# A change to a kernel

A Trainium2 kernel in Tile. Each change is traced through the code before it is run; then its result is given, and at the end why.

## The inputs

From the reference program:

~~~python
D_MODEL = 2048
BATCH = 1
SEQ = 256
DEPTH = 1
D_MIX = D_MODEL
HEAD_DIM = 128
N_Q_HEADS = 8
N_KV_HEADS = 2
GROUP = N_Q_HEADS // N_KV_HEADS
ATTN_W = N_Q_HEADS * HEAD_DIM
LRU_W = D_MIX - ATTN_W
LRU_BLOCKS = 8
LRU_BW = LRU_W // LRU_BLOCKS
LRU_C = 8.0
CONV_W = 4
CONV_LEFT = 2
D_FF = 5632
PLE_DIM = 256
GRID_W = 64
ROPE_THETA = 10000.0
AXIS_DIM = HEAD_DIM // 2
Q_BLOCK = 128
EPS = 1e-6
IN_COLS = ATTN_W + 2 * N_KV_HEADS * HEAD_DIM + 2 * LRU_W
kernel_name = "hymba_style_bidir_attn_rglru_macaron_layer"
_drawn_inputs = setup_inputs
def setup_inputs(seed: int = 0) -> dict:
    key = jax.random.key(seed)
    ks = jax.random.split(key, 32)
    f32 = jnp.float32
    def w(k, shape, fan_in, gain=1.0):
        return jax.random.normal(k, shape, f32) * (gain * fan_in ** -0.5)
    def gain(k, shape):
        return jnp.ones(shape, f32) + 0.01 * jax.random.normal(k, shape, f32)
    a0 = jax.random.uniform(ks[20], (DEPTH, 2, LRU_W), f32, 0.9, 0.999)
    sg = a0 ** (1.0 / LRU_C)
    lam = jnp.log(sg) - jnp.log1p(-sg)
    return {
        "x": jax.random.normal(ks[0], (BATCH, SEQ, D_MODEL), f32),
        "p": jax.random.normal(ks[1], (DEPTH, BATCH, SEQ, PLE_DIM), f32),
        "norm_ffn1": gain(ks[2], (DEPTH, D_MODEL)),
        "w1_ffn1": w(ks[3], (DEPTH, D_MODEL, D_FF), D_MODEL),
        "w3_ffn1": w(ks[4], (DEPTH, D_MODEL, D_FF), D_MODEL),
        "w2_ffn1": w(ks[5], (DEPTH, D_FF, D_MODEL), D_FF),
        "norm_mix": gain(ks[6], (DEPTH, D_MODEL)),
        "w_in": w(ks[7], (DEPTH, D_MODEL, IN_COLS), D_MODEL),
        "q_norm": gain(ks[8], (DEPTH, HEAD_DIM)),
        "k_norm": gain(ks[9], (DEPTH, HEAD_DIM)),
        "conv_w": w(ks[10], (DEPTH, CONV_W, LRU_W), CONV_W),
        "conv_b": 0.01 * jax.random.normal(ks[11], (DEPTH, LRU_W), f32),
        "lru_wa": w(ks[12], (DEPTH, 2, LRU_BLOCKS, LRU_BW, LRU_BW), LRU_BW),
        "lru_ba": 0.01 * jax.random.normal(ks[13], (DEPTH, 2, LRU_BLOCKS, LRU_BW), f32),
        "lru_wi": w(ks[14], (DEPTH, 2, LRU_BLOCKS, LRU_BW, LRU_BW), LRU_BW),
        "lru_bi": 0.01 * jax.random.normal(ks[15], (DEPTH, 2, LRU_BLOCKS, LRU_BW), f32),
        "lru_lambda": lam,
        "w_out": w(ks[16], (DEPTH, D_MIX, D_MODEL), D_MIX),
        "norm_ffn2": gain(ks[17], (DEPTH, D_MODEL)),
        "w1_ffn2": w(ks[18], (DEPTH, D_MODEL, D_FF), D_MODEL),
        "w3_ffn2": w(ks[19], (DEPTH, D_MODEL, D_FF), D_MODEL),
        "w2_ffn2": w(ks[21], (DEPTH, D_FF, D_MODEL), D_FF),
        "norm_ple": gain(ks[22], (DEPTH, D_MODEL)),
        "w_ple_gate": w(ks[23], (DEPTH, D_MODEL, D_MODEL), D_MODEL),
        "w_ple_proj": w(ks[24], (DEPTH, PLE_DIM, D_MODEL), PLE_DIM),
        "norm_final": gain(ks[25], (D_MODEL,)),
    }
def setup_inputs(seed=0):
    import zlib
    import numpy as np
    out = dict(_drawn_inputs(seed))
    spreads = {}
    factors = {'norm_ffn1': 8.0,
     'norm_mix': 8.0,
     'q_norm': 35.146,
     'k_norm': 35.557,
     'lru_ba': 64.0,
     'lru_bi': 49.407,
     'norm_ffn2': 200.0,
     'norm_ple': 200.0,
     'norm_final': 161.505,
     'p': 29.903,
     'conv_b': 8.0,
     'w_ple_gate': 46.456,
     'w_ple_proj': 29.737}
    for name, (base, spread) in spreads.items():
        noise = np.random.default_rng([zlib.crc32(name.encode()), seed]).standard_normal(out[name].shape)
        drawn = base * np.exp(spread * noise) if base else spread * noise
        out[name] = __import__('jax').numpy.asarray(drawn.astype(out[name].dtype))
    for name, factor in factors.items():
        out[name] = (out[name] * factor).astype(out[name].dtype)
    return out
~~~

## The kernel

This version passes the check below.

~~~python
import math
from contextlib import contextmanager
import numpy as np
import concourse.bass as bass
import concourse.tile as tile
from concourse import mybir
from concourse.masks import make_identity
from concourse._compat import with_exitstack
F32 = mybir.dt.float32
F32R = mybir.dt.float32r
AF = mybir.ActivationFunctionType
ALU = mybir.AluOpType
AX = mybir.AxisListType
PSUM = bass.MemoryType.PSUM
P = 128
D = 2048
S = 256
NH = S // P
FF = 5632
C = 512
NKD = D // P
NFC = FF // C
EPS = 1e-6
HD = 128
GRID_W = 64
THETA = 10000.0
O_G1, O_GM, O_G2, O_GP = 0, 16, 32, 48
O_BA, O_BI, O_LAM, O_CW, O_CB = 64, 80, 96, 112, 144
N_PAR = 152
@with_exitstack
def hymba_layer(ctx, tc, xT, x, pT, w1a, w3a, w2a, win, lruw, wout, w1b, w3b, w2b,
                wgate, wple, par, qkg, rope, gfin, out):
    nc = tc.nc
    const = ctx.enter_context(tc.tile_pool(name="const", bufs=1))
    wraw = ctx.enter_context(tc.tile_pool(name="wraw", bufs=3))
    wspl = ctx.enter_context(tc.tile_pool(name="wspl", bufs=4))
    act = ctx.enter_context(tc.tile_pool(name="act", bufs=4))
    mid = ctx.enter_context(tc.tile_pool(name="mid", bufs=19))
    tok = ctx.enter_context(tc.tile_pool(name="tok", bufs=7))
    sml = ctx.enter_context(tc.tile_pool(name="sml", bufs=4))
    acc = ctx.enter_context(tc.tile_pool(name="acc", bufs=5, space=PSUM))
    trp = ctx.enter_context(tc.tile_pool(name="trp", bufs=3, space=PSUM))
    def f32(ap):
        return ap.bitcast(F32)
    def flat(ap):
        return ap.rearrange("p a b -> p (a b)")
    def split(src, hi, lo):
        nc.scalar.copy(hi, src)
        nc.vector.tensor_tensor(lo, src, f32(hi), op=ALU.subtract)
    def split_gain(src, gain, hi, lo):
        nc.scalar.activation(hi, src, AF.Copy, scale=gain)
        nc.vector.scalar_tensor_tensor(lo, src, gain, f32(hi), op0=ALU.mult, op1=ALU.subtract)
    def wtiles(src, nk, step=4):
        step = min(step, nk)
        raw = wraw.tile([P, 4, C], F32, tag="raw", name="raw")
        for j in range(0, nk, step):
            nc.sync.dma_start(raw[:, j:j + step, :], src[:, j * C:(j + step) * C].rearrange(
                "p (k n) -> p k n", n=C))
        got = []
        for j in range(0, nk, 2):
            hi = wspl.tile([P, 2, C], F32R, tag="whi", name="whi")
            lo = wspl.tile([P, 2, C], F32R, tag="wlo", name="wlo")
            for i in range(0, 2, min(step, 2)):
                e = i + min(step, 2)
                split(raw[:, j + i:j + e, :], hi[:, i:e, :], lo[:, i:e, :])
            got += [(hi[:, 0, :], lo[:, 0, :]), (hi[:, 1, :], lo[:, 1, :])]
        return got
    @contextmanager
    def later(n):
        at = tc.cur_priority
        tc.cur_priority = at + n
        yield
        tc.cur_priority = at
    def mm3(ps, ah, al, wh, wl, first, last):
        nc.tensor.matmul(ps, lhsT=ah, rhs=wh, start=first, stop=False)
        nc.tensor.matmul(ps, lhsT=ah, rhs=wl, start=False, stop=False)
        nc.tensor.matmul(ps, lhsT=al, rhs=wh, start=False, stop=last)
    def proj(aT, srcs, nk=4, steps=(4, 4, 4, 4)):
        ps = [acc.tile([P, C], F32, tag="acc", name="acc") for _ in range(NH)]
        n = len(srcs)
        for g in range(n):
            if callable(aT[g]):
                aT[g] = aT[g]()
            hi, lo = aT[g]
            ws = wtiles(srcs[g], nk, steps[g % 4])
            for k in range(nk):
                for h in range(NH):
                    cols = slice(h * P, (h + 1) * P)
                    mm3(ps[h], hi[:, k, cols], lo[:, k, cols], *ws[k],
                        first=(g == 0 and k == 0), last=(g == n - 1 and k == nk - 1))
        return ps
    def act_pair(pool, tag):
        return (pool.tile([P, 4, S], F32R, tag=f"{tag}", name=f"{tag}_hi"),
                pool.tile([P, 4, S], F32R, tag=f"{tag}", name=f"{tag}_lo"))
    def act_pair2(tag):
        return (act.tile([P, 4, S], F32R, tag=f"{tag}_hi", name=f"{tag}_hi"),
                act.tile([P, 4, S], F32R, tag=f"{tag}_lo", name=f"{tag}_lo"))
    par_sb = const.tile([P, N_PAR], F32, name="par_sb")
    def first_act(g):
        def make():
            xr = mid.tile([P, 4, S], F32, tag="mid", name="xr")
            step = 2 if g == 0 else 4
            hi, lo = act_pair2("aT")
            for k in range(0, 4, step):
                nc.sync.dma_start(flat(xr[:, k:k + step, :]), xT[g, :, k * S:(k + step) * S])
                if g == 0 and k == 0:
                    nc.sync.dma_start(par_sb, par)
            for k in range(4):
                split_gain(xr[:, k, :], par_sb[:, O_G1 + 4 * g + k:O_G1 + 4 * g + k + 1],
                           hi[:, k, :], lo[:, k, :])
            return hi, lo
        return make
    a1 = [first_act(g) for g in range(4)]
    x_sb = const.tile([P, NH, D], F32, name="x_sb")
    ident = const.tile([P, P], F32, name="ident")
    make_identity(nc, ident)
    mhalf = const.tile([P, 8], F32, name="mhalf")
    nc.gpsimd.memset(mhalf, -0.5)
    def rsqrt(dst, ssum, n, width):
        v = sml.tile([P, 8], F32, tag="rs_v", name="rs_v")[:, :width]
        nc.vector.tensor_scalar(v, ssum, 1.0 / n, EPS, op0=ALU.mult, op1=ALU.add)
        nc.gpsimd.tensor_tensor(dst, v, mhalf[:, :width], op=ALU.pow)
    def square_sum(dst, src):
        junk = tok.tile([P, C], F32, tag="tok", name="junk")
        nc.scalar.activation(junk, src, AF.Square, accum_out=dst)
    def new_ssq():
        return sml.tile([P, NH, 4], F32, tag="ssq", name="ssq", bufs=2)
    def inv_rms(ssq):
        s = sml.tile([P, NH], F32, tag="ssum", name="ssum", bufs=2)
        nc.vector.reduce_sum(s, ssq, axis=AX.X)
        r = sml.tile([P, NH], F32, tag="inv", name="inv", bufs=2)
        rsqrt(r, s, D, NH)
        return r
    def transpose_into(blocks, evac):
        for b in range(2):
            ps = trp.tile([P, 2, S], F32, tag="tr", name="tr")
            for j in range(2):
                for h in range(NH):
                    nc.tensor.transpose(ps[:, j, h * P:(h + 1) * P],
                                        blocks[h][:, (2 * b + j) * P:(2 * b + j + 1) * P], ident)
            evac(b, ps)
    def residual(ps, n, scale):
        for h in range(NH):
            xs = x_sb[:, h, n * C:(n + 1) * C]
            nc.vector.scalar_tensor_tensor(xs, ps[h], scale, xs, op0=ALU.mult, op1=ALU.add)
    def next_act(n, gain_at, ssq):
        hi, lo = act_pair2("aT")
        def evac(b, ps):
            for j in range(2):
                k = 2 * b + j
                at = gain_at + 4 * n + k
                split_gain(ps[:, j, :], par_sb[:, at:at + 1], hi[:, k, :], lo[:, k, :])
        blocks = [x_sb[:, h, n * C:(n + 1) * C] for h in range(NH)]
        transpose_into(blocks, evac)
        for h in range(NH):
            square_sum(ssq[:, h, n:n + 1], blocks[h])
        return hi, lo
    def ffn(aT, norm, w1, w3, w2, gain_at, steps):
        r = None
        for part, (c0, c1) in enumerate(((0, 6), (6, NFC))):
            hT = []
            for c in range(c0, c1):
                pg = proj(aT, [w1[c, g] for g in range(4)], steps=steps if c == 0 else (4, 4, 4, 4))
                if r is None:
                    r = norm()
                sg = []
                for h in range(NH):
                    s = tok.tile([P, C], F32, tag="tok", name="sg")
                    nc.scalar.activation(s, pg[h], AF.Silu, scale=r[:, h:h + 1])
                    sg.append(s)
                pu = proj(aT, [w3[c, g] for g in range(4)])
                hs = []
                for h in range(NH):
                    t = tok.tile([P, C], F32, tag="tok", name="hs")
                    nc.vector.scalar_tensor_tensor(t, pu[h], r[:, h:h + 1], sg[h],
                                                   op0=ALU.mult, op1=ALU.mult)
                    hs.append(t)
                hi, lo = act_pair(mid, "mid")
                transpose_into(hs, lambda b, ps: split(
                    ps, hi[:, 2 * b:2 * b + 2, :], lo[:, 2 * b:2 * b + 2, :]))
                hT.append((hi, lo))
            done = part == 1
            nxt = []
            ssq = new_ssq() if done else None
            for n in range(4):
                ps = proj(hT, [w2[n, g] for g in range(c0, c1)])
                residual(ps, n, 0.5)
                if done:
                    nxt.append(next_act(n, gain_at, ssq))
        return nxt, inv_rms(ssq)
    def first_norm():
        for h in range(NH):
            nc.sync.dma_start(x_sb[:, h, :], x[h * P:(h + 1) * P, :])
        ssq = new_ssq()
        for h in range(NH):
            for n in range(4):
                square_sum(ssq[:, h, n:n + 1], x_sb[:, h, n * C:(n + 1) * C])
        return inv_rms(ssq)
    am, rm = ffn(a1, first_norm, w1a, w3a, w2a, O_GM, (1, 2, 4, 4))
    early = tc.cur_priority
    tc.cur_priority = early - 2000
    qkg_sb = tok.tile([P, C], F32, tag="tok", name="qkg_sb").rearrange("p (a d) -> p a d", d=HD)
    nc.sync.dma_start(qkg_sb, qkg.rearrange("p (a d) -> p a d", d=HD))
    rope_sb = tok.tile([P, C], F32, tag="tok", name="rope_sb")
    nc.sync.dma_start(rope_sb, rope)
    rope_sb = rope_sb.rearrange("p (a h d) -> p a h d", a=2, d=HD)
    tabs = const.tile([P, 2, 2, NH, HD], F32, name="tabs")
    for m in range(2):
        for t in range(2):
            for h in range(NH):
                nc.vector.tensor_mul(tabs[:, m, t, h, :], rope_sb[:, t, h, :], qkg_sb[:, 2 * m + t, :])
    cneg = const.tile([P, 16], F32, name="cneg")
    lam = par_sb[:, O_LAM:O_LAM + 16]
    t0 = sml.tile([P, 16], F32, tag="l0", name="l0", bufs=1)
    t1 = sml.tile([P, 16], F32, tag="l1", name="l1", bufs=1)
    t2 = sml.tile([P, 16], F32, tag="l2", name="l2", bufs=1)
    neg = sml.tile([P, 16], F32, tag="l3", name="l3", bufs=1)
    nc.vector.tensor_scalar(neg, lam, -1.0, None, op0=ALU.mult)
    nc.vector.tensor_tensor(t0, lam, neg, op=ALU.min)
    nc.scalar.activation(t0, t0, AF.Exp)
    nc.vector.tensor_scalar(t1, t0, 2.0, None, op0=ALU.add)
    nc.vector.reciprocal(t1, t1)
    nc.vector.tensor_mul(t0, t0, t1)
    nc.vector.tensor_mul(t1, t0, t0)
    nc.vector.tensor_scalar(t2, t1, 1.0 / 17, 1.0 / 15, op0=ALU.mult, op1=ALU.add)
    for k in (13, 11, 9, 7, 5, 3, 1):
        nc.vector.tensor_mul(t2, t2, t1)
        nc.vector.tensor_scalar(t2, t2, 1.0 / k, None, op0=ALU.add)
    nc.vector.tensor_mul(t2, t2, t0)
    nc.vector.tensor_scalar(neg, neg, 0.0, None, op0=ALU.max)
    nc.vector.scalar_tensor_tensor(t2, t2, 2.0, neg, op0=ALU.mult, op1=ALU.add)
    nc.vector.tensor_scalar(cneg, t2, -8.0, None, op0=ALU.mult)
    chalf = const.tile([P, 16], F32, name="chalf")
    nc.vector.tensor_scalar(chalf, t2, 4.0, None, op0=ALU.mult)
    tc.cur_priority = early
    def mtile(name):
        return mid.tile([P, 4, S], F32, tag="mid", name=name)
    uc, ucs = [], []
    for g in range(2):
        pu = proj(am, [win[3 + g, k] for k in range(4)])
        us = []
        for h in range(NH):
            t = tok.tile([P, C], F32, tag="tok", name="us")
            nc.scalar.activation(t, pu[h], AF.Copy, scale=rm[:, h:h + 1])
            us.append(t)
        u = mtile("uc")
        def conv(b, ps, u=u, g=g):
            for j in range(2):
                k = 2 * b + j
                blk = 4 * g + k
                def w(tap):
                    at = O_CW + 8 * tap + blk
                    return par_sb[:, at:at + 1]
                o, i = u[:, k, :], ps[:, j, :]
                nc.scalar.activation(o, i, AF.Identity, scale=w(2),
                                     bias=par_sb[:, O_CB + blk:O_CB + blk + 1])
                for tap, so, si in ((0, slice(2, S), slice(0, S - 2)),
                                    (1, slice(1, S), slice(0, S - 1)),
                                    (3, slice(0, S - 1), slice(1, S))):
                    nc.vector.scalar_tensor_tensor(o[:, so], i[:, si], w(tap), o[:, so],
                                                   op0=ALU.mult, op1=ALU.add)
        transpose_into(us, conv)
        hi, lo = act_pair(mid, "mid")
        split(u, hi, lo)
        uc.append(u)
        ucs.append((hi, lo))
    hsum = [None, None]
    def gates(d):
        raw = wraw.tile([P, 4, C], F32, tag="raw", name="raw")
        nc.sync.dma_start(raw, lruw[d].rearrange("p (k n) -> p k n", n=C))
        ws = []
        for m in range(2):
            hi = mid.tile([P, 2, C], F32R, tag="mid", name="gw_hi")
            lo = mid.tile([P, 2, C], F32R, tag="mid", name="gw_lo")
            split(raw[:, 2 * m:2 * m + 2, :], hi, lo)
            ws.append((hi, lo))
        made = []
        for g in range(2):
            hi, lo = ucs[g]
            for m in range(2):
                o = mtile("gate")
                wh, wl = ws[m][0][:, g, :], ws[m][1][:, g, :]
                for b in range(2):
                    ps = trp.tile([P, 2, S], F32, tag="tr", name="tr")
                    for j in range(2):
                        k = 2 * b + j
                        wc = slice(k * P, (k + 1) * P)
                        mm3(ps[:, j, :], wh[:, wc], wl[:, wc], hi[:, k, :], lo[:, k, :], True, True)
                    for j in range(2):
                        k = 2 * b + j
                        at = (O_BA, O_BI)[m] + 8 * d + 4 * g + k
                        nc.scalar.activation(o[:, k, :], ps[:, j, :], AF.Sigmoid,
                                             bias=par_sb[:, at:at + 1])
                made.append(o)
        for g in range(2):
            t, i = made[2 * g:2 * g + 2]
            a = mtile("a")
            for k in range(4):
                at = 8 * d + 4 * g + k
                nc.scalar.activation(a[:, k, :], t[:, k, :], AF.Exp, scale=cneg[:, at:at + 1])
                nc.scalar.activation(t[:, k, :], t[:, k, :], AF.Tanh, scale=chalf[:, at:at + 1])
            made.append(a)
        for g in range(2):
            t, i = made[2 * g:2 * g + 2]
            a = made[4 + g]
            nc.scalar.activation(flat(t), flat(t), AF.Sqrt)
            nc.gpsimd.tensor_tensor(flat(i), flat(i), flat(uc[g]), op=ALU.mult)
            nc.vector.scalar_tensor_tensor(flat(t), flat(a), 1.0, flat(t), op0=ALU.add, op1=ALU.mult)
            nc.vector.tensor_mul(flat(t), flat(t), flat(i))
            for k in range(4):
                rev = slice(None, None, -1) if d else slice(None)
                nc.vector.tensor_tensor_scan(i[:, k, rev], a[:, k, rev], t[:, k, rev], 0.0,
                                             op0=ALU.mult, op1=ALU.add)
            if d:
                nc.gpsimd.tensor_tensor(flat(i), flat(i), flat(hsum[g]), op=ALU.add)
            hsum[g] = i
    with later(100):
        gates(0)
    with later(220):
        gates(1)
    def head_rms(src, nh, half):
        ss = sml.tile([P, 4], F32, tag="qss", name="qss")[:, :nh]
        junk = tok.tile([P, C], F32, tag="tok", name="junk")
        for i in range(nh):
            nc.scalar.activation(junk[:, i * HD:(i + 1) * HD], src[:, i * HD:(i + 1) * HD],
                                 AF.Square, accum_out=ss[:, i:i + 1])
        rs = sml.tile([P, 4], F32, tag="qrs", name="qrs")[:, :nh]
        rsqrt(rs, ss, HD, nh)
        return rs
    def rotate(src, nh, half, m):
        sv = src.rearrange("p (h d) -> p h d", d=HD)
        w = nh * HD
        sq = tok.tile([P, C], F32, tag="tok", name="sq")[:, :w].rearrange("p (h d) -> p h d", d=HD)
        cb = tabs[:, m, 0, half, :].unsqueeze(1).broadcast_to([P, nh, HD])
        sb = tabs[:, m, 1, half, :].unsqueeze(1).broadcast_to([P, nh, HD])
        for e in range(2):
            nc.vector.tensor_tensor(sq[:, :, e::2], sv[:, :, 1 - e::2], sb[:, :, e::2], op=ALU.mult)
        nc.vector.tensor_tensor(sv, sv, cb, op=ALU.mult)
        nc.vector.tensor_tensor(sv, sv, sq, op=ALU.add)
        return src
    kv = []
    pkv = proj(am, [win[2, k] for k in range(4)])
    kro = []
    for h in range(NH):
        t = tok.tile([P, C], F32, tag="kv", name="kv", bufs=2)
        nc.scalar.activation(t, pkv[h], AF.Copy, scale=rm[:, h:h + 1])
        kv.append(t)
        rs = head_rms(t[:, 0:2 * HD], 2, h)
        for j in range(2):
            nc.vector.tensor_scalar(t[:, j * HD:(j + 1) * HD], t[:, j * HD:(j + 1) * HD],
                                    rs[:, j:j + 1], None, op0=ALU.mult)
        kro.append(rotate(t[:, 0:2 * HD], 2, h, 1))
    kT = mtile("kT")[:, 0:2, :]
    ps = trp.tile([P, 2, S], F32, tag="tr", name="tr")
    for j in range(2):
        for h in range(NH):
            nc.tensor.transpose(ps[:, j, h * P:(h + 1) * P], kro[h][:, j * P:(j + 1) * P], ident)
    nc.scalar.copy(kT, ps)
    scale = 1.0 / math.sqrt(HD)
    mixT = []
    for qc in range(2):
        pq = proj(am, [win[qc, k] for k in range(4)])
        qro, qsc = [], []
        for h in range(NH):
            t = tok.tile([P, C], F32, tag="tok", name="qs")
            nc.scalar.activation(t, pq[h], AF.Copy, scale=rm[:, h:h + 1])
            rs = head_rms(t, 4, h)
            qs = sml.tile([P, 4], F32, tag="qsc", name="qsc")
            nc.vector.tensor_scalar(qs, rs, scale, None, op0=ALU.mult)
            qsc.append(qs)
            qro.append(rotate(t, 4, h, 0))
        qT = mtile("qT")
        transpose_into(qro, lambda b, ps: nc.scalar.copy(qT[:, 2 * b:2 * b + 2, :], ps))
        hi, lo = act_pair(mid, "mid")
        for hp in range(2):
            pn = []
            for h in range(NH):
                ps = trp.tile([P, 2, S], F32, tag="tr", name="tr")
                for j in range(2):
                    nc.tensor.matmul(ps[:, j, :], lhsT=qT[:, 2 * hp + j, h * P:(h + 1) * P],
                                     rhs=kT[:, qc, :], start=True, stop=True)
                st = sml.tile([P, 4, 2], F32, tag="st", name="st")
                nc.vector.reduce_max(st[:, 0, :], ps, axis=AX.X)
                hq = qsc[h][:, 2 * hp:2 * hp + 2]
                nc.vector.scalar_tensor_tensor(st[:, 1, :], st[:, 0, :], -1.0, hq,
                                               op0=ALU.mult, op1=ALU.mult)
                pt = tok.tile([P, C], F32, tag="tok", name="pt").rearrange("p (j s) -> p j s", s=S)
                for j in range(2):
                    nc.scalar.activation(pt[:, j, :], ps[:, j, :], AF.Exp, scale=hq[:, j:j + 1],
                                         bias=st[:, 1, j:j + 1], accum_out=st[:, 2, j:j + 1])
                nc.vector.reciprocal(st[:, 3, :], st[:, 2, :])
                for j in range(2):
                    nc.vector.tensor_scalar(pt[:, j, :], pt[:, j, :], st[:, 3, j:j + 1], None,
                                            op0=ALU.mult)
                pn.append(pt)
            po = trp.tile([P, 2, S], F32, tag="tr", name="po")
            for j in range(2):
                ps = trp.tile([P, 2, S], F32, tag="tr", name="tr")
                for sb in range(2):
                    for h in range(NH):
                        nc.tensor.transpose(ps[:, sb, h * P:(h + 1) * P],
                                            pn[h][:, j, sb * P:(sb + 1) * P], ident)
                pT_sb = tok.tile([P, C], F32, tag="tok", name="pT_sb").rearrange("p (j s) -> p j s", s=S)
                nc.scalar.copy(pT_sb, ps)
                for sb in range(2):
                    nc.tensor.matmul(po[:, j, :], lhsT=kv[sb][:, (2 + qc) * HD:(3 + qc) * HD],
                                     rhs=pT_sb[:, sb, :], start=sb == 0, stop=sb == 1)
            split(po, hi[:, 2 * hp:2 * hp + 2, :], lo[:, 2 * hp:2 * hp + 2, :])
        mixT.append((hi, lo))
    for g in range(2):
        py = proj(am, [win[5 + g, k] for k in range(4)])
        ys = []
        for h in range(NH):
            t = tok.tile([P, C], F32, tag="tok", name="ys")
            nc.scalar.activation(t, py[h], AF.Gelu_apprx_tanh, scale=rm[:, h:h + 1])
            ys.append(t)
        hi, lo = act_pair(mid, "mid")
        hs = hsum[g]
        def times(b, ps, hs=hs, hi=hi, lo=lo):
            part = hs[:, 2 * b:2 * b + 2, :]
            nc.vector.tensor_tensor(part, ps, part, op=ALU.mult)
            split(part, hi[:, 2 * b:2 * b + 2, :], lo[:, 2 * b:2 * b + 2, :])
        transpose_into(ys, times)
        mixT.append((hi, lo))
    a2, ssq2 = [], new_ssq()
    for n in range(4):
        ps = proj(mixT, [wout[n, g] for g in range(4)])
        residual(ps, n, 1.0)
        a2.append(next_act(n, O_G2, ssq2))
    r2 = inv_rms(ssq2)
    ap, rp = ffn(a2, lambda: r2, w1b, w3b, w2b, O_GP, (4, 4, 4, 4))
    pr = wraw.tile([P, 4, C], F32, tag="raw", name="raw")
    nc.sync.dma_start(pr[:, 0, :], pT)
    pp = mid.tile([P, 4, S], F32R, tag="mid", name="pp")
    split(pr[:, 0, :].rearrange("p (k t) -> p k t", t=S), pp[:, 0:2, :], pp[:, 2:4, :])
    gf = []
    for n in range(2):
        t = mtile("gf")
        nc.sync.dma_start(flat(t), gfin[n * 1024:(n + 1) * 1024].partition_broadcast(P))
        gf += [flat(t[:, 0:2, :]), flat(t[:, 2:4, :])]
    ssq3 = new_ssq()
    def embed(n):
        pe = []
        for ps in proj([(pp[:, 0:2, :], pp[:, 2:4, :])], [wple[n]], nk=2):
            t = tok.tile([P, C], F32, tag="tok", name="pe")
            nc.scalar.copy(t, ps)
            pe.append(t)
        return pe
    def gated(n, h, ps, pe):
        xs = x_sb[:, h, n * C:(n + 1) * C]
        s = tok.tile([P, C], F32, tag="tok", name="gs")
        nc.scalar.activation(s, ps, AF.Sigmoid, scale=rp[:, h:h + 1])
        nc.vector.tensor_mul(s, s, pe)
        nc.vector.tensor_add(xs, xs, s)
        square_sum(ssq3[:, h, n:n + 1], xs)
        return xs
    for n in range(3):
        pe = embed(n)
        pg = proj(ap, [wgate[n, g] for g in range(4)])
        for h in range(NH):
            xs = gated(n, h, pg[h], pe[h])
            nc.vector.tensor_mul(xs, xs, gf[n])
    pe = embed(3)
    held = []
    for g in range(4):
        raw = wraw.tile([P, 4, C], F32, tag="raw", name="raw")
        nc.sync.dma_start(raw, wgate[3, g].rearrange("p (k n) -> p k n", n=C))
        for j in range(0, 4, 2):
            hi = mid.tile([P, 2, C], F32R, tag="mid", name="wh_hi")
            lo = mid.tile([P, 2, C], F32R, tag="mid", name="wh_lo")
            split(raw[:, j:j + 2, :], hi, lo)
            held += [(hi[:, 0, :], lo[:, 0, :]), (hi[:, 1, :], lo[:, 1, :])]
    for h in range(NH):
        ps = acc.tile([P, C], F32, tag="acc", name="acc")
        for k in range(NKD):
            hi, lo = ap[k // 4]
            cols = slice(h * P, (h + 1) * P)
            mm3(ps, hi[:, k % 4, cols], lo[:, k % 4, cols], *held[k], first=k == 0, last=k == NKD - 1)
        xs = gated(3, h, ps, pe[h])
        ss = sml.tile([P, 1], F32, tag="fss", name="fss")
        nc.vector.reduce_sum(ss, ssq3[:, h, :], axis=AX.X)
        rf = sml.tile([P, 1], F32, tag="frs", name="frs")
        rsqrt(rf, ss, D, 1)
        for n in (3, 0, 1, 2):
            xs = x_sb[:, h, n * C:(n + 1) * C]
            if n == 3:
                nc.vector.scalar_tensor_tensor(xs, xs, rf, gf[3], op0=ALU.mult, op1=ALU.mult)
            elif n == 2:
                nc.vector.tensor_scalar(xs, xs, rf, None, op0=ALU.mult)
            else:
                nc.scalar.activation(xs, xs, AF.Copy, scale=rf)
            nc.sync.dma_start(out[h * P:(h + 1) * P, n * C:(n + 1) * C], xs)
def _tiles(w, kg=4):
    k, n = w.shape
    t = w.reshape(k // (kg * P), kg, P, n // C, C).transpose(3, 0, 2, 1, 4)
    return np.ascontiguousarray(t).reshape(n // C, k // (kg * P), P, kg * C)
def _cols(v):
    return np.ascontiguousarray(v.reshape(-1, P).T)
def _rope_tables():
    f = np.float32
    rows = S // GRID_W
    r = np.repeat(np.arange(rows, dtype=f), GRID_W)
    c = np.tile(np.arange(GRID_W, dtype=f), rows)
    ax = HD // 2
    inv = np.power(f(THETA), -np.arange(0, ax, 2, dtype=f) / f(ax)).astype(f)
    ang = np.concatenate([r[:, None] * inv, c[:, None] * inv], axis=-1).astype(f)
    cos, sin = np.cos(ang), np.sin(ang)
    cf = np.repeat(cos, 2, axis=-1)
    sf = np.stack([-sin, sin], axis=-1).reshape(S, HD)
    both = np.stack([cf, sf]).reshape(2, NH, P, HD).transpose(2, 0, 1, 3)
    return np.ascontiguousarray(both.reshape(P, 2 * NH * HD).astype(f))
def kernel(x, p, norm_ffn1, w1_ffn1, w3_ffn1, w2_ffn1, norm_mix, w_in, q_norm, k_norm,
           conv_w, conv_b, lru_wa, lru_ba, lru_wi, lru_bi, lru_lambda, w_out,
           norm_ffn2, w1_ffn2, w3_ffn2, w2_ffn2, norm_ple, w_ple_gate, w_ple_proj, norm_final):
    import concourse.bacc as bacc
    from concourse.bass_utils import run_bass_kernel_spmd
    A = np.asarray
    x0 = A(x)[0]
    lru = np.stack([A(lru_wa)[0], A(lru_wi)[0]]).reshape(2, 2, 2, 4, P, P)
    lru = np.ascontiguousarray(lru.transpose(1, 4, 0, 2, 3, 5)).reshape(2, P, 4 * C)
    par = np.concatenate([_cols(A(v)[0]) for v in (norm_ffn1, norm_mix, norm_ffn2, norm_ple, lru_ba,
                                                   lru_bi, lru_lambda, conv_w, conv_b)], axis=1)
    def swapped(v):
        return v.reshape(-1, 2)[:, ::-1].reshape(-1)
    qn, kn = A(q_norm)[0], A(k_norm)[0]
    qkg = np.concatenate([qn, swapped(qn), kn, swapped(kn)])
    arrays = {
        "xT": np.ascontiguousarray(x0.T.reshape(4, 4, P, S).transpose(0, 2, 1, 3)).reshape(4, P, 4 * S),
        "x": x0,
        "pT": np.ascontiguousarray(A(p)[0, 0].T.reshape(2, P, S).transpose(1, 0, 2)).reshape(P, 2 * S),
        "w1a": _tiles(A(w1_ffn1)[0]), "w3a": _tiles(A(w3_ffn1)[0]), "w2a": _tiles(A(w2_ffn1)[0]),
        "win": _tiles(A(w_in)[0]),
        "lruw": lru,
        "wout": _tiles(A(w_out)[0]),
        "w1b": _tiles(A(w1_ffn2)[0]), "w3b": _tiles(A(w3_ffn2)[0]), "w2b": _tiles(A(w2_ffn2)[0]),
        "wgate": _tiles(A(w_ple_gate)[0]),
        "wple": _tiles(A(w_ple_proj)[0], 2)[:, 0],
        "par": par,
        "qkg": np.broadcast_to(qkg, (P, 4 * HD)),
        "rope": _rope_tables(),
        "gfin": A(norm_final),
    }
    nc = bacc.Bacc("TRN2", target_bir_lowering=False, num_devices=1)
    sent, args = {}, []
    for name, a in arrays.items():
        a = np.ascontiguousarray(a)
        sent[f"in_{name}"] = a
        args.append(nc.dram_tensor(f"in_{name}", a.shape, mybir.dt.from_np(a.dtype), kind="ExternalInput").ap())
    args.append(nc.dram_tensor("out_0", (S, D), F32, kind="ExternalOutput").ap())
    with tile.TileContext(nc, schedule_with_timeline_sim=True) as tc:
        hymba_layer(tc, *args)
    r = run_bass_kernel_spmd(nc, [sent], core_ids=[0])
    return r.results[0]["out_0"].reshape(1, S, D)
~~~

## The check

Each version is built for the chip and then run in the instruction-level simulator with its race detector on. The run must end, and the outputs must be finite and agree with the reference within bounds. A version can fail by a data race, a semaphore race, a deadlock, NaN or inf, wrong values, a read of memory that it has not written, or a refusal by the build. The simulator fills memory that was never written with NaN and refuses most reads of bytes that still belong to an earlier tile. Tile gives a tile its slot at its first write; tiles of one tag take their slots in the order in which the code first writes them, while other ready work may be reordered; a deadlock over slots is found when the kernel is built.

## Change 1, to the kernel above

~~~diff
--- before.py
+++ after.py
@@ -27,6 +27,7 @@
 O_G1, O_GM, O_G2, O_GP = 0, 16, 32, 48
 O_BA, O_BI, O_LAM, O_CW, O_CB = 64, 80, 96, 112, 144
 N_PAR = 152
+LATER = 60
 @with_exitstack
 def hymba_layer(ctx, tc, xT, x, pT, w1a, w3a, w2a, win, lruw, wout, w1b, w3b, w2b,
                 wgate, wple, par, qkg, rope, gfin, out):
@@ -50,11 +51,12 @@
     def split_gain(src, gain, hi, lo):
         nc.scalar.activation(hi, src, AF.Copy, scale=gain)
         nc.vector.scalar_tensor_tensor(lo, src, gain, f32(hi), op0=ALU.mult, op1=ALU.subtract)
+    newest = [None]
     def wtiles(src, nk, step=4):
         step = min(step, nk)
         raw = wraw.tile([P, 4, C], F32, tag="raw", name="raw")
         for j in range(0, nk, step):
-            nc.sync.dma_start(raw[:, j:j + step, :], src[:, j * C:(j + step) * C].rearrange(
+            newest[0] = nc.sync.dma_start(raw[:, j:j + step, :], src[:, j * C:(j + step) * C].rearrange(
                 "p (k n) -> p k n", n=C))
         got = []
         for j in range(0, nk, 2):
@@ -230,21 +232,12 @@
     nc.vector.tensor_scalar(neg, neg, 0.0, None, op0=ALU.max)
     nc.vector.scalar_tensor_tensor(t2, t2, 2.0, neg, op0=ALU.mult, op1=ALU.add)
     nc.vector.tensor_scalar(cneg, t2, -8.0, None, op0=ALU.mult)
-    chalf = const.tile([P, 16], F32, name="chalf")
-    nc.vector.tensor_scalar(chalf, t2, 4.0, None, op0=ALU.mult)
     tc.cur_priority = early
     def mtile(name):
         return mid.tile([P, 4, S], F32, tag="mid", name=name)
-    uc, ucs = [], []
-    for g in range(2):
-        pu = proj(am, [win[3 + g, k] for k in range(4)])
-        us = []
-        for h in range(NH):
-            t = tok.tile([P, C], F32, tag="tok", name="us")
-            nc.scalar.activation(t, pu[h], AF.Copy, scale=rm[:, h:h + 1])
-            us.append(t)
+    def conv(us):
         u = mtile("uc")
-        def conv(b, ps, u=u, g=g):
+        def taps(b, ps):
             for j in range(2):
                 k = 2 * b + j
                 blk = 4 * g + k
@@ -259,65 +252,69 @@
                                     (3, slice(0, S - 1), slice(1, S))):
                     nc.vector.scalar_tensor_tensor(o[:, so], i[:, si], w(tap), o[:, so],
                                                    op0=ALU.mult, op1=ALU.add)
-        transpose_into(us, conv)
+        transpose_into(us, taps)
         hi, lo = act_pair(mid, "mid")
         split(u, hi, lo)
-        uc.append(u)
-        ucs.append((hi, lo))
-    hsum = [None, None]
-    def gates(d):
+        return u, hi, lo
+    def scans(g, u, hi, lo):
         raw = wraw.tile([P, 4, C], F32, tag="raw", name="raw")
-        nc.sync.dma_start(raw, lruw[d].rearrange("p (k n) -> p k n", n=C))
-        ws = []
-        for m in range(2):
-            hi = mid.tile([P, 2, C], F32R, tag="mid", name="gw_hi")
-            lo = mid.tile([P, 2, C], F32R, tag="mid", name="gw_lo")
-            split(raw[:, 2 * m:2 * m + 2, :], hi, lo)
-            ws.append((hi, lo))
-        made = []
-        for g in range(2):
-            hi, lo = ucs[g]
+        load = nc.sync.dma_start(raw, lruw[g].rearrange("p (k n) -> p k n", n=C))
+        tc.add_manual_dep(newest[0].ins, load.ins.name, mybir.DependencyInfo(
+            mybir.DependencyClass.NoSync, mybir.DependencyReason.DATA), reason="loads in order")
+        r, i = [], []
+        for d in range(2):
+            wh = mid.tile([P, 2, C], F32R, tag="mid", name="gw_hi")
+            wl = mid.tile([P, 2, C], F32R, tag="mid", name="gw_lo")
+            split(raw[:, 2 * d:2 * d + 2, :], wh, wl)
             for m in range(2):
                 o = mtile("gate")
-                wh, wl = ws[m][0][:, g, :], ws[m][1][:, g, :]
                 for b in range(2):
                     ps = trp.tile([P, 2, S], F32, tag="tr", name="tr")
                     for j in range(2):
                         k = 2 * b + j
                         wc = slice(k * P, (k + 1) * P)
-                        mm3(ps[:, j, :], wh[:, wc], wl[:, wc], hi[:, k, :], lo[:, k, :], True, True)
+                        mm3(ps[:, j, :], wh[:, m, wc], wl[:, m, wc], hi[:, k, :], lo[:, k, :],
+                            True, True)
                     for j in range(2):
                         k = 2 * b + j
                         at = (O_BA, O_BI)[m] + 8 * d + 4 * g + k
                         nc.scalar.activation(o[:, k, :], ps[:, j, :], AF.Sigmoid,
                                              bias=par_sb[:, at:at + 1])
-                made.append(o)
-        for g in range(2):
-            t, i = made[2 * g:2 * g + 2]
-            a = mtile("a")
-            for k in range(4):
-                at = 8 * d + 4 * g + k
-                nc.scalar.activation(a[:, k, :], t[:, k, :], AF.Exp, scale=cneg[:, at:at + 1])
-                nc.scalar.activation(t[:, k, :], t[:, k, :], AF.Tanh, scale=chalf[:, at:at + 1])
-            made.append(a)
-        for g in range(2):
-            t, i = made[2 * g:2 * g + 2]
-            a = made[4 + g]
-            nc.scalar.activation(flat(t), flat(t), AF.Sqrt)
-            nc.gpsimd.tensor_tensor(flat(i), flat(i), flat(uc[g]), op=ALU.mult)
-            nc.vector.scalar_tensor_tensor(flat(t), flat(a), 1.0, flat(t), op0=ALU.add, op1=ALU.mult)
-            nc.vector.tensor_mul(flat(t), flat(t), flat(i))
+                (r, i)[m].append(o)
+        a = []
+        for d in range(2):
+            t = mtile("a")
+            cb = cneg[:, 8 * d + 4 * g:8 * d + 4 * g + 4].unsqueeze(2).broadcast_to([P, 4, S])
+            nc.gpsimd.tensor_tensor(r[d], r[d], cb, op=ALU.mult)
+            nc.scalar.activation(flat(t), flat(r[d]), AF.Exp)
+            nc.scalar.activation(flat(r[d]), flat(r[d]), AF.Tanh, scale=-0.5)
+            a.append(t)
+        for d in range(2):
+            nc.scalar.activation(flat(r[d]), flat(r[d]), AF.Sqrt)
+            nc.gpsimd.tensor_tensor(flat(i[d]), flat(i[d]), flat(u), op=ALU.mult)
+            nc.vector.scalar_tensor_tensor(flat(r[d]), flat(a[d]), 1.0, flat(r[d]),
+                                           op0=ALU.add, op1=ALU.mult)
+            nc.vector.tensor_mul(flat(r[d]), flat(r[d]), flat(i[d]))
             for k in range(4):
                 rev = slice(None, None, -1) if d else slice(None)
-                nc.vector.tensor_tensor_scan(i[:, k, rev], a[:, k, rev], t[:, k, rev], 0.0,
+                nc.vector.tensor_tensor_scan(i[d][:, k, rev], a[d][:, k, rev], r[d][:, k, rev], 0.0,
                                              op0=ALU.mult, op1=ALU.add)
-            if d:
-                nc.gpsimd.tensor_tensor(flat(i), flat(i), flat(hsum[g]), op=ALU.add)
-            hsum[g] = i
-    with later(100):
-        gates(0)
-    with later(220):
-        gates(1)
+        nc.gpsimd.tensor_tensor(flat(i[0]), flat(i[0]), flat(i[1]), op=ALU.add)
+        return i[0]
+    def token_major(ps, func):
+        got = []
+        for h in range(NH):
+            t = tok.tile([P, C], F32, tag="tok", name="us")
+            nc.scalar.activation(t, ps[h], func, scale=rm[:, h:h + 1])
+            got.append(t)
+        return got
+    ucs, hsum = [], []
+    for g in range(2):
+        us = token_major(proj(am, [win[3 + g, k] for k in range(4)]), AF.Copy)
+        if g:
+            with later(LATER):
+                hsum.append(scans(0, *ucs[0]))
+        ucs.append(conv(us))
     def head_rms(src, nh, half):
         ss = sml.tile([P, 4], F32, tag="qss", name="qss")[:, :nh]
         junk = tok.tile([P, C], F32, tag="tok", name="junk")
@@ -356,6 +353,8 @@
         for h in range(NH):
             nc.tensor.transpose(ps[:, j, h * P:(h + 1) * P], kro[h][:, j * P:(j + 1) * P], ident)
     nc.scalar.copy(kT, ps)
+    with later(LATER):
+        hsum.append(scans(1, *ucs[1]))
     scale = 1.0 / math.sqrt(HD)
     mixT = []
     for qc in range(2):
@@ -408,12 +407,7 @@
             split(po, hi[:, 2 * hp:2 * hp + 2, :], lo[:, 2 * hp:2 * hp + 2, :])
         mixT.append((hi, lo))
     for g in range(2):
-        py = proj(am, [win[5 + g, k] for k in range(4)])
-        ys = []
-        for h in range(NH):
-            t = tok.tile([P, C], F32, tag="tok", name="ys")
-            nc.scalar.activation(t, py[h], AF.Gelu_apprx_tanh, scale=rm[:, h:h + 1])
-            ys.append(t)
+        ys = token_major(proj(am, [win[5 + g, k] for k in range(4)]), AF.Gelu_apprx_tanh)
         hi, lo = act_pair(mid, "mid")
         hs = hsum[g]
         def times(b, ps, hs=hs, hi=hi, lo=lo):
@@ -517,7 +511,7 @@
     A = np.asarray
     x0 = A(x)[0]
     lru = np.stack([A(lru_wa)[0], A(lru_wi)[0]]).reshape(2, 2, 2, 4, P, P)
-    lru = np.ascontiguousarray(lru.transpose(1, 4, 0, 2, 3, 5)).reshape(2, P, 4 * C)
+    lru = np.ascontiguousarray(lru.transpose(2, 4, 1, 0, 3, 5)).reshape(2, P, 4 * C)
     par = np.concatenate([_cols(A(v)[0]) for v in (norm_ffn1, norm_mix, norm_ffn2, norm_ple, lru_ba,
                                                    lru_bi, lru_lambda, conv_w, conv_b)], axis=1)
     def swapped(v):
~~~

### Trace

1. The hunks, in order.
   - The constant `LATER = 60` is added.
   - `newest` keeps the last DMA handle made by `wtiles`.
   - `chalf` is removed.
   - The old conv loop becomes `conv(us)` with inner `taps`.
   - `gates(d)` becomes `scans(g, u, hi, lo)`. It uses tags "raw", "mid" and "tr", has a manual dependency, multiplies by broadcast `cneg` on GpSimd, and runs whole-tile Exp, Tanh and Sqrt.
   - `token_major` uses tag "tok".
   - `scans(0)` is called between the second projection and `conv`. `scans(1)` is called after `kT`.
   - The Gelu loop uses `token_major`.
   - The host layout of `lru` changes its transpose.

2. Host layout. `lru` has axes (m, d, g, k, in, out) = (2,2,2,4,128,128). `transpose(2, 4, 1, 0, 3, 5)` gives (g, in, d, m, k, out), reshaped to (2, 128, 2048). `raw` is [128, 4, 512], so row index 2d+m holds k*128+out. The split takes `raw[:, 2 * d:2 * d + 2, :]`, and `wh[:, m, wc]` with `wc = k*128` picks block (d, m, g, k). At g=1, d=1, m=1, k=3 this is raw row 3, columns 384 to 511, which is the input gate, backward, block 7. The bias `(O_BA, O_BI)[m] + 8 * d + 4 * g + k` is 80+8+4+3 = 95, the last BI column. The layout agrees.

3. Which `g` does `taps` read in `blk = 4 * g + k`? `conv` has no parameter `g`, so the name is the layer's loop variable. `conv(us)` is called inside `for g in range(2)`, and `transpose_into` calls `evac` at once. The trips use g=0 and g=1, so blocks 0 to 3 and then 4 to 7. `scans(0, ...)` in between has its own parameter `g` and does not rebind the outer one. Closed.

4. The algebra. Before: a = exp(cneg·r), then tanh(chalf·r) with chalf = 4·t2 and cneg = -8·t2. Now `r[d]` becomes r·cneg, Exp reads it unscaled, and Tanh takes scale -0.5, giving tanh(4·t2·r). Tanh is written in place after Exp has read the tile, so a tracked WAR orders the two. The product is not positive because t2 is a softplus, so the Sqrt input is not negative and gives no NaN. (1+a)·sqrt(tanh) is still sqrt(1-a²). The remaining difference is rounding.

5. Legality of the new GpSimd operand. `cneg[:, 8d+4g:8d+4g+4].unsqueeze(2).broadcast_to([P, 4, S])` has steps (1, 0) and counts (4, 256), and stays within partition rows. At d=1, g=1 it reads columns 12 to 15 of 16. All operands are F32 in SBUF, so the ban on GpSimd in PSUM is not touched. `r[d]` is written in full by four sigmoid slices k=0..3 before the read. `cneg` is written in full in the early block. The input and output share the same pattern, which is elementwise in place. The Trainium skill's GPSIMD page says each core serves its own 16 partitions, and the scaling moves nothing across partitions. The ScalarE readers wait through Tile's tracking.

6. PSUM in `scans`. `ps` is [128, 2, 256] F32, or 2048 bytes: one bank. `mm3(..., True, True)` for j=0 issues start, accumulate, accumulate. Then j=1 starts in the same bank. Could its start spoil j=0? The Trainium skill's PSUM page says the start clears bits and not data, and matmuls complete in program order. Group j=0 has received all three products by then and takes no more. Both halves are written before the sigmoids read. Three "tr" slots rotate and each is freed by its two sigmoids.

7. Scan outputs. For d=0 and d=1, `i[d]` is first multiplied by `u`, then consumed into `r[d]`, and then overwritten by four scans covering k=0..3. The reversed views cover all 256 columns for d=1. `i[0] += i[1]` follows. `hsum` is appended with g=0 before g=1, and the Gelu loop reads `hsum[g]` after both. Nothing rewrites `u` in the meantime.

8. Slots of "mid", 19 buffers. First-write order is u0, hi0, lo0; ten tiles in `scans(0)` (wh, wl, two gates, twice, then two `a`); u1, hi1, lo1; kT; ten in `scans(1)`; then qT and the pairs. `scans(0)` peaks at 3+10 = 13 even with no early release, and conv 1 and kT make 17. `scans(1)` can run to its end once scan 0 has left only `i[0]`: 1+3+1+10 = 15. Scan 0 needs no tile made after it. At the mixing stage two `hsum`, kT, qT and eight `mixT` tiles total at most 12. No cycle.

9. Slots of "tok", 7 buffers. The two `us` of g=1 are held across `scans(0)`, which takes no "tok" tile. `conv(us)` then frees them. Its "tr" tiles come after the eight of scan 0, which wait only for the gate load, the hi/lo of u0 and sigmoids. No cycle. The Gelu tiles are two per trip as before.

10. The "raw" tag, 3 buffers. The gate load for g=0 is first written after the four loads of projection 3+1. Its slot waits for a raw tile three places back, whose split needs only wspl slots drained by those matmuls. The kv projection's loads follow it. The +60 priority only delays it.

11. The manual edge: `tc.add_manual_dep(newest[0].ins, load.ins.name, ...)`. For `scans(0)`, `newest` is the load of `win[4, 3]`; for `scans(1)` it is the load of `win[2, 3]`. Both precede `load` in the code, and both are the first write of their raw tile. Which way does the edge point? Read as from the earlier to the later, it agrees with the tag's order and adds no constraint. Read as the first waiting for the second, the `win` load would wait for a gate load that the tag places after it, which is a cycle at build. The argument names "from" and "to" and the reason "loads in order" fit the first reading. No printed line states the implementation, so this stays a residual risk. The class is NoSync between two instructions of one queue, so it removes no semaphore on data.

12. Priorities and names. `later` restores `cur_priority` after each block. `rm` is defined before `token_major` and is still the mixer's norm when Gelu uses it. Nothing reads `chalf`, `uc` or `made` any more. SBUF falls by the 64 bytes per partition of `chalf`.

13. Forecast: layout, signs, coverage of reads, bank use and slots all close. The riskiest new access is the in-place GpSimd scaling of `r[d]` ahead of Exp and Tanh. It is closed by the complete sigmoid writes and Tile's tracked dependencies. The one open place is the direction of the manual edge; if reversed, it would be a build deadlock. The natural reading is consistent with a pass.

Verdict before the run: it passes the check (chance of passing: 69 in 100).

### Result

The version deadlocked.

~~~text
DeadlockException: Deadlock detected!
  line 544, in kernel: with tile.TileContext(nc, schedule_with_timeline_sim=True) as tc:
~~~

## Trying a fix

Step 11 names this fault. The `DeadlockException`, raised where `TileContext` closes, fits its reversed reading of `add_manual_dep`: `newest[0].ins` waits for `load`, whose "raw" tile comes later. The repair must make `load` the waiting side; swapping both arguments keeps the intended order and serves both `scans` calls.

~~~diff
--- before.py
+++ after.py
@@ -260,5 +260,5 @@
         raw = wraw.tile([P, 4, C], F32, tag="raw", name="raw")
         load = nc.sync.dma_start(raw, lruw[g].rearrange("p (k n) -> p k n", n=C))
-        tc.add_manual_dep(newest[0].ins, load.ins.name, mybir.DependencyInfo(
+        tc.add_manual_dep(load.ins, newest[0].ins.name, mybir.DependencyInfo(
             mybir.DependencyClass.NoSync, mybir.DependencyReason.DATA), reason="loads in order")
         r, i = [], []
~~~

The edge now holds the gate load behind the last `win` load, the order that the "raw" tag already keeps, so it closes no cycle. The message names no instruction, so a slot cycle could still be the cause; the recounted "mid" demand, 17 tiles through kT plus two gate weights, reaches 19 with earlier tiles of scan 0 free to leave. "tok" and "tr" also drain in order. Values are unaffected by the swap. Chance of passing: 90 in 100.

The patched version passed the check.

The run confirms that the swap ends the deadlock and that the values stay within bounds; the patched version was not run on a chip. The patch cures the fault for the check and gives up no part of the change. The edge repeats an order that tag "raw" already keeps, so making `load` the waiting side is not the only repair: by the check's rule, leaving out the call would keep the same order, though that was not run. The one edited line serves both `scans` calls; no run tested either edge alone.

## Why change 1 failed

The rule that decides the case: an ordering edge between two loads that are the first writes of their tiles must agree with the order in which tiles of their tag are first written, which the check states as code order. `NoSync` adds no semaphore but still constrains the ordering. The swap, in the only line that differs, shows that the first argument is the instruction held back: under the other reading the patched version would be the one with the cycle. Before the change no manual edge existed, and the tag alone ordered these loads.

On a chip. The build stops while the instructions are being ordered, so no program exists and nothing reaches a chip.

The trace in hindsight. Step 11 went wrong. It set out the exact cycle, "the `win` load would wait for a gate load that the tag places after it, which is a cycle at build", then took the harmless direction because the call's names and `reason="loads in order"` "fit the first reading". The reason string states an intention and fixes no direction.

The argument types hinted the other way: an instruction object first, then only a name. That suggests an instruction receiving the name of its predecessor, and the patched version, which passed with the two swapped, bears it out; no printed line states it. Step 10 had already placed the gate load after the `win` loads, so one question about the argument roles decided the case.

Step 13 repeated the assumption as "The natural reading is consistent with a pass" and ranked the GpSimd scaling as riskiest, although step 11 held the only open cycle. The counts recheck: ten "mid" tiles per scan, peaks of 13, 17 and 15 against 19, eight "tr" tiles per scan, and 64 bytes for `chalf`.

To carry over. When a change adds `tc.add_manual_dep`, establish which argument is the waiting instruction and see that the edge closes no cycle with the orders already in force. Between first writes of tiles of one tag, the tag's first-write order is one of these. The call's reason string does not settle the direction.
